# A change to a kernel

A Trainium2 kernel in raw Bass. Each change is traced through the code before it is run; then its result is given, and at the end why.

## The inputs

From the reference program:

~~~python
D_MODEL = 1024
BATCH = 1
SEQ = 128
DEPTH = 2
DEC_BATCH = 1
DEC_SEQ = 128
PAST_LEN = 128
GRID_W = 64
N_EVEN = (DEPTH + 1) // 2
N_ODD = DEPTH // 2
MLA_HEADS = 8
QK_NOPE = 64
QK_ROPE = 32
QK_HEAD = QK_NOPE + QK_ROPE
V_HEAD = 64
Q_LORA = 256
KV_LORA = 128
ROPE_THETA = 10000.0
MLA_WIDTH = MLA_HEADS * V_HEAD
SC_GROUPS = 8
SC_WIDTH = D_MODEL // 2
SC_KERNEL = 3
IN0_WIDTH = Q_LORA + KV_LORA + QK_ROPE + 3 * SC_WIDTH
IN0_SPLITS = (Q_LORA, Q_LORA + KV_LORA, Q_LORA + KV_LORA + QK_ROPE,
              Q_LORA + KV_LORA + QK_ROPE + SC_WIDTH, Q_LORA + KV_LORA + QK_ROPE + 2 * SC_WIDTH)
CONF_KERNEL = 31
D_FF = 2816
N_EXPERTS = 8
TOP_K = 2
D_FF_EXPERT = 3584
Q_BLOCK = 128
EPS = 1e-6
kernel_name = "hybrid_mla_shortconv_conformer_moe_dit_step"
~~~

The reference program's inputs, by name, type and shape:

~~~text
x_prompt: float32 [1, 128, 1024]
x_sample: float32 [1, 128, 1024]
cache_ckv: float32 [1, 1, 128, 128]
cache_kpe: float32 [1, 1, 128, 32]
c: float32 [1, 1024]
c_ctx: float32 [1024]
ada_w: float32 [2, 1024, 6144]
ada_b: float32 [2, 6144]
norm_mix: float32 [2, 1024]
norm_ffn: float32 [2, 1024]
w_in: float32 [1, 1024, 1952]
q_a_norm: float32 [1, 256]
w_qb: float32 [1, 256, 768]
kv_a_norm: float32 [1, 128]
w_kvb: float32 [1, 128, 1024]
q_norm: float32 [1, 96]
k_norm: float32 [1, 96]
w_sc: float32 [1, 3, 512]
w_o: float32 [1, 1024, 1024]
ffn_gu: float32 [1, 1024, 5632]
ffn_down: float32 [1, 2816, 1024]
conv_pw1: float32 [1, 1024, 2048]
conv_pw1_b: float32 [1, 2048]
conv_dw: float32 [1, 31, 1024]
conv_dw_b: float32 [1, 1024]
conv_ln_g: float32 [1, 1024]
conv_ln_b: float32 [1, 1024]
conv_pw2: float32 [1, 1024, 1024]
conv_pw2_b: float32 [1, 1024]
router: float32 [1, 1024, 8]
moe_gu: float32 [1, 8, 1024, 7168]
moe_down: float32 [1, 8, 3584, 1024]
~~~

## The kernel

This version passes the check below. Parts that the changes do not touch are left out, as marked.

~~~python
import concourse.bass as bass
from concourse import mybir
from contextlib import ExitStack
F32 = mybir.dt.float32
F32R = mybir.dt.float32r
I32 = mybir.dt.int32
ALU = mybir.AluOpType
ACT = mybir.ActivationFunctionType
AX = mybir.AxisListType.X
P = 128
D = 1024
KT = D // P
KH = KT // 2
TILES = 2
HEADS, NOPE, ROPE, VH = 8, 64, 32, 64
QK = NOPE + ROPE
# ... lines 17 to 21 left out
D_FF, D_FFE, EXPERTS = 2816, 3584, 8
UNIT = 256
UC = UNIT // P
EPS = 1e-6
SCALE = float(QK) ** -0.5
# ... lines 27 to 31 left out
C_ID, C_BEFORE, C_ONES, C_IOTA = 0, P, 2 * P, 3 * P
# ... lines 33 to 36 left out
C_END = C_SUMB + 2 * P
# ... lines 38 to 56 left out
def plan():
# ... lines 58 to 76 left out
    order.extend([("wo", h, kh) for h in (0, 1) for kh in (0, 1)])
# ... lines 78 to 82 left out
    order.extend([("pw2", h, kh) for h in (0, 1) for kh in (0, 1)])
# ... lines 84 to 86 left out
STREAM = {p: n for n, p in enumerate(ORDER)}
DIRECT = [p for p in ORDER if p[0] == "ada"]
SPLIT = [p for p in ORDER if p[0] != "ada"]
NUM = {p: n for n, p in enumerate(SPLIT)}
DNUM = {p: n for n, p in enumerate(DIRECT)}
N_DENSE = len(ORDER)
N_SPLIT = len(SPLIT)
UNITS_E = D_FFE // UNIT
STREAM_E = ffn_stream(UNITS_E)
NUM_E = {p: n for n, p in enumerate(STREAM_E)}
# ... lines 97 to 102 stand in the diff
def build(nc, t, outs):
    ctx = ExitStack()
    with ctx:
        def sb(name, shape, dt=F32, where=None):
            return (where or ctx).enter_context(nc.sbuf_tensor(name, shape, dt))
        ring = ExitStack()
        raw = sb("raw", [P, RAWS, PIECE], where=ring)
# ... lines 110 to 114 left out
        hidH = sb("hidH", [P, KT, TILES * P], F32R)
        hidL = sb("hidL", [P, KT, TILES * P], F32R)
        gate = sb("gate", [P, TILES, D])
        ph = ExitStack()
        upH = sb("upH", [P, 2, UC, TILES * P], F32R, where=ph)
        upL = sb("upL", [P, 2, UC, TILES * P], F32R, where=ph)
        ph.close()
        ph = ExitStack()
        vTpad = sb("vTpad", [P, SCC, TILES, P + 2], where=ph)
        ph.close()
        sb("up_space", [P, 4 * UC * TILES * P])
        const = sb("const", [P, C_END])
# ... lines 127 to 134 left out
        router_w = sb("router_w", [P, KT, EXPERTS])
        ph = ExitStack()
        z0 = sb("z0", [P, TILES, Z0], where=ph)
        kv_lat = sb("kv_lat", [P, 3, KV_LORA], where=ph)
        kpe_c = sb("kpe_c", [P, ROPE], where=ph)
        kv_gain = sb("kv_gain", [P, KV_LORA], where=ph)
        q_gain = sb("q_gain", [P, QK], where=ph)
        k_gain = sb("k_gain", [P, QK], where=ph)
        vals = sb("vals", [P, 3, HEADS, VH], where=ph)
        qT = sb("qT", [QK, TILES, HEADS, P], where=ph)
        kT = sb("kT", [QK, 3, HEADS, P], where=ph)
        work = sb("work", [P, 3 * HEADS * P], where=ph)
        ph.close()
        ph = ExitStack()
        act = sb("act", [P, 2, TILES, UNIT], where=ph)
        ph.close()
        ph = ExitStack()
        ag = sb("ag", [P, 2, TILES, 512], where=ph)
        uT = sb("uT", [P, KT, TILES, P + 2 * PAD], where=ph)
        sg = sb("sg", [P, UC, TILES, P], where=ph)
        sq = sb("sq", [P, KT, TILES * P], where=ph)
        diag = sb("diag", [P, DIAGS, P], where=ph)
        stat = sb("stat", [P, 2, TILES * P], where=ph)
        pw2_b = sb("pw2_b", [1, D], where=ph)
        ph.close()
# ... lines 160 to 176 stand in the diff
        bank = ctx.enter_context(nc.psum_tensor("bank", [P, 8, 512], F32))
        ident = const[:, C_ID:C_ID + P]
        hid4 = hid[:, :, :].rearrange("p k (t n) -> p k t n", t=TILES)
        xhat = hid[:, :, :].rearrange("p k n -> p (k n)").rearrange("p (t d) -> p t d", t=TILES)
        stage = hid[:, :, :].rearrange("p k n -> p (k n)").rearrange("p (w t n) -> p w t n", w=2, t=TILES)
        gbT = gate[:, :, :].rearrange("p t d -> p (t d)")[:, 0:SCC * TILES * P].rearrange(
# ... lines 183 to 191 left out
        def S(name):
            if name not in sems:
                sems[name] = ctx.enter_context(nc.semaphore(name))
            return sems[name]
# ... lines 196 to 204 left out
        def cat(ap):
            return ap.rearrange("p a b -> p (a b)")
# ... lines 207 to 220 left out
        def width(piece):
# ... lines 222 to 225 left out
            if piece[0] == "win" and piece[1] == 0:
                return KH * Z0
            return PIECE
        def gu_parts(w_gu, ff, u, kh):
            v = w_gu.rearrange("(h k p) n -> h p k n", p=P, k=KH)[kh]
            return v[:, :, u * UNIT:(u + 1) * UNIT], v[:, :, ff + u * UNIT:ff + (u + 1) * UNIT]
        def col_part(w, kh, c0, cw):
            return w.rearrange("(h k p) n -> h p k n", p=P, k=KH)[kh][:, :, c0:c0 + cw]
# ... lines 234 to 237 left out
        def _(sp):
            def load(n, piece):
# ... lines 240 to 248 left out
                if kind in ("ffn", "pw1") and piece[1] != "d":
                    w, ff = (t["ffn_gu"][0], D_FF) if kind == "ffn" else (t["conv_pw1"][0], D)
                    dst = w_slot(raw, slot, (KH, 2, UNIT))
                    g, u = gu_parts(w, ff, piece[2], "ab".index(piece[1]))
                    sp.dma_start(dst[:, :, 0, :], g).then_inc(arrived, 16)
                    sp.dma_start(dst[:, :, 1, :], u).then_inc(arrived, 16)
                    return 32
                if kind == "ffn":
                    dst = w_slot(raw, slot, (UC, D))
                    src = t["ffn_down"][0].rearrange("(u c p) n -> u p c n", p=P, c=UC)[piece[2]]
                elif kind == "ada":
                    (l, c), kh = piece[1], piece[2]
                    dst = w_slot(raw, slot, (KH, 512))
                    src = col_part(t["ada_w"][l], kh, c * 512, 512)
                elif kind == "win":
                    c0, cw = W_CHUNK[piece[1]]
                    dst = w_slot(raw, slot, (KH, cw))
                    src = col_part(t["w_in"][0], piece[2], c0, cw)
                elif kind == "qb":
                    dst = w_slot(raw, slot, (2, HEADS * QK))
                    src = t["w_qb"][0].rearrange("(k p) n -> p k n", p=P)
                elif kind == "kvb":
                    dst = w_slot(raw, slot, (1, D))
                    src = t["w_kvb"][0].rearrange("(k p) n -> p k n", p=P)
                else:
                    w = t["w_o"][0] if kind == "wo" else t["conv_pw2"][0]
                    dst = w_slot(raw, slot, (KH, 512))
                    src = col_part(w, piece[2], piece[1] * 512, 512)
                sp.dma_start(dst, src).then_inc(arrived, 16)
# ... lines 278 to 280 left out
            def expert_load(e, first, i, free):
# ... lines 282 to 285 left out
                if kind == "d":
                    src = t["moe_down"][0].rearrange("e (u c p) n -> e u p c n", p=P, c=UC)
                    sp.dma_start(w_slot(raw, slot, (UC, D)), src[bass.ds(e, 1), u]).then_inc(arrived, 16)
                else:
                    kh = "ab".index(kind)
                    v = t["moe_gu"][0].rearrange("e (h k p) n -> e h p k n", p=P, k=KH)[bass.ds(e, 1), kh]
                    dst = w_slot(raw, slot, (KH, 2, UNIT))
                    c0 = u * UNIT
                    sp.dma_start(dst[:, :, 0, :], v[:, :, :, c0:c0 + UNIT]).then_inc(arrived, 16)
                    sp.dma_start(dst[:, :, 1, :], v[:, :, :, D_FFE + c0:D_FFE + c0 + UNIT]).then_inc(arrived, 16)
            def experts(passes):
# ... lines 297 to 308 left out
                with sp.Fori(1 if lead else 0, EXPERTS) as e:
                    for i in range(PER_E):
                        expert_load(e, first, i,
                                    lambda: sp.wait_ge(S("piece_used"), e * PER_E + (split + i - RAWS + 1)))
# ... lines 313 to 327 left out
        def expert_value(first, i):
# ... lines 329 to 331 left out
            passes = (first - N_DENSE) // (EXPERTS * PER_E)
            return slot_total(slot) + passes * EXPERTS * per + within, per
        @block.gpsimd
        def _(pool):
# ... lines 336 to 341 left out
            def gate_bias(i):
                l, c0 = i // 2, (2 if i % 2 == 0 else 5) * D
                src = t["ada_b"][l:l + 1, c0:c0 + D].partition_broadcast(P)
# ... lines 345 to 348 left out
                for tt in range(TILES):
                    pool.dma_start(gate[:, tt, :], src).then_inc(S("gate_bias"), 16)
# ... lines 351 to 366 left out
        def _(a):
            st = Steps(a)
            a.dma_start(const[:, :], t["table"]).then_inc(S("const_in"), 16)
# ... lines 370 to 379 left out
            for name, src in rows.items():
                a.dma_start(prow[ROWS[name]:ROWS[name] + src.shape[0], 0, :], src).then_inc(S("rows_in"), 16)
            a.dma_start(prow[0:96, 1, :], t["ada_b"].rearrange("l (r f) -> (l r) f", f=P)).then_inc(S("rows_in"), 16)
            for half in range(2):
                src = t["conv_dw"][0].rearrange("j (r f) -> (j r) f", f=P)[half * 124:(half + 1) * 124, :]
                a.dma_start(prow[0:124, 2 + half, :], src).then_inc(S("rows_in"), 16)
# ... lines 386 to 394 left out
            def high_part(n, w=PIECE):
# ... lines 396 to 399 left out
                a.activation(high[:, n % SPLITS, 0:w], raw[:, m % RAWS, 0:w], ACT.Copy).then_inc(S("high_ready"), 1)
# ... lines 401 to 457 left out
            def head_transposes_out(i):
                dst = qT[:, i] if i < 2 else kT[:, i - 2]
# ... lines 460 to 463 left out
            def values_out(i):
                b0 = (4, 0, 2)[i]
                a.wait_ge(S("heads_in"), 3 + i)
                src = cat(bank[:, b0:b0 + 2, :]).rearrange("p (h d) -> p h d", h=HEADS)[:, :, NOPE:]
# ... lines 468 to 524 left out
            for u in range(n_units):
# ... lines 526 to 534 left out
                for v in ([u - 1] if u >= 1 else []) + ([u] if u + 1 == n_units else []):
# ... lines 536 to 538 left out
                    src = bank[:, 6, :].rearrange("p (t c n) -> p c t n", t=TILES, c=UC)
                    st.mark(a.activation(upH[:, v % 2].rearrange("p c (t n) -> p c t n", t=TILES), src, ACT.Copy),
# ... lines 541 to 544 left out
            def glu_gate(u):
# ... lines 546 to 548 left out
                for c in range(UC):
                    k = u * UC + c
                    src = bank[:, 4:6, (UC + c) * P:(UC + c + 1) * P]
                    st.mark(a.activation(sg[:, c], src, ACT.Sigmoid,
# ... lines 553 to 562 left out
            for u in range(4):
# ... lines 564 to 568 left out
                for tt in range(TILES):
                    st.mark(a.activation(ag[:, u % 2, tt, :], bank[:, 2 * (u % 2) + tt, :], ACT.Copy), "ag_ready")
# ... lines 571 to 575 left out
            for k in range(DVE_TILES, KT):
                for j in range(TAPS):
# ... lines 578 to 580 left out
                    st.mark(a.activation(diag[:, i % DIAGS, :], ident, ACT.Copy,
# ... lines 582 to 598 left out
            for tt in range(TILES):
                st.mark(a.activation(hidH[:, :, tt * P:(tt + 1) * P], hid4[:, :, tt, :], ACT.Copy), "hid_high")
            named("pw2", 1, 1)
            def first_expert(kind, u):
# ... lines 603 to 606 left out
                a.activation(high[:, m % SPLITS, :], raw[:, n % RAWS, :], ACT.Copy).then_inc(S("high_ready"), 1)
# ... lines 608 to 611 left out
            first_expert("a", 1)
            for tt in range(TILES):
                a.wait_ge(S("tok_T"), tt + 1)
                st.mark(a.activation(tokH[:, tt, :], cat(bank[:, 2 * tt:2 * tt + 2, :]), ACT.Copy), "tok_high")
            a.wait_ge(S("top2_diff"), 1)
            st.mark(a.activation(small[:, 2:4], small[:, 0:2], ACT.Exp), "top2_exp")
# ... lines 618 to 632 stand in the diff
                    value, per = expert_value(first, i)
                    a.wait_ge(S(f"raw_in{n % RAWS}"), e * per + value)
                    a.wait_ge(S("piece_used"), e * PER_E + (m - SPLITS + 1))
                    a.activation(high[:, m % SPLITS, :], raw[:, n % RAWS, :], ACT.Copy).then_inc(S("high_ready"), 1)
                def silu(e, u):
                    a.wait_ge(S("piece_used"), e * PER_E + (split + NUM_E[("b", u)] + 1))
                    a.activation(eact[:, u % 2, :], bank[:, u % 2, 0:UNIT], ACT.Silu).then_inc(S("e_silu"), 1)
                def act_high(e, w):
                    a.wait_ge(S("e_T"), e * UNITS_E + (ge * UNITS_E + w + 1))
                    if w >= 2:
                        a.wait_ge(S("piece_used"), e * PER_E + (split + NUM_E[("d", w - 2)] + 1))
                    a.activation(upH[:, w % 2, :, 0:P], bank[:, 2 + w % 2, 0:UNIT].rearrange(
                        "p (c n) -> p c n", c=UC), ACT.Copy).then_inc(S("e_high"), 1)
                def parts(e, i0, i1, last=True):
                    for i in range(i0, i1):
                        if i < PER_E:
# ... lines 649 to 670 stand in the diff
                            S("out_high"), 1)
                    if not last:
                        parts(e, PER_E + LEAD - 1, PER_E + LEAD, last)
                        silu(e + 1, 0)
# ... lines 675 to 687 stand in the diff
            with a.If(most > P):
                experts(N_DENSE + EXPERTS * PER_E, N_SPLIT + EXPERTS * PER_E, 1)
        @block.vector
        def _(v):
            st = Steps(v)
# ... lines 693 to 698 left out
            def mean_square(i):
                v.wait_ge(S("sum_sq"), 2 * i + 2)
                st.do(v.tensor_scalar(small[:, 0:2], small[:, 16:18], 1.0 / D, EPS, ALU.mult, ALU.add), "ms_ready")
# ... lines 702 to 706 left out
            def gain_scale(i):
# ... lines 708 to 710 left out
                st.do(v.scalar_tensor_tensor(aff[:, :, :], mod[:, l, 2 * w + 1], 1.0, g, ALU.add, ALU.mult),
                      "aff_ready")
            def modulate_context(i):
                l, w = i // 2, i % 2
                v.wait_ge(S("xhat_T"), i + 1)
                for k in range(KT):
                    st.mark(v.tensor_scalar(hid4[:, k, 0, :], bank[:, k // 4, (k % 4) * P:(k % 4 + 1) * P],
                                            aff[:, k, 0:1], mod[:, l, 2 * w, k, 0:1], ALU.mult, ALU.add),
                            "hid_ctx" if k == KT - 1 else "hid_parts")
            def hidden_low(high_count):
                for tt in range(TILES):
                    v.wait_ge(S("hid_high"), high_count + tt + 1)
                    st.mark(v.tensor_tensor(hidL[:, :, tt * P:(tt + 1) * P], hid4[:, :, tt, :],
                                            hidH[:, :, tt * P:(tt + 1) * P].bitcast(F32), ALU.subtract), "hid_low")
# ... lines 725 to 732 left out
            def mod_out(chunk, b):
                l, c = chunk
                v.wait_ge(S("ada_summed"), ada_n[0])
                dst = mod[:, l, {0: 0, 1: 1, 3: 2, 4: 3}[c // 2], (c % 2) * 4:(c % 2) * 4 + 4, :]
                bias = ada_bT[:, l * 48 + c * 4:l * 48 + c * 4 + 4].unsqueeze(2).to_broadcast([P, 4, 2])
                st.do(v.tensor_tensor(dst, bank[:, b, 0:8].rearrange("p (k c) -> p k c", c=2), bias, ALU.add),
                      "ada_out")
            def gate_out(chunk, b):
                c0 = (chunk[1] % 2) * 512
# ... lines 742 to 744 left out
                for tt in range(TILES):
                    dst = gate[:, tt, c0:c0 + 512]
                    st.do(v.tensor_tensor(dst, bank[:, b + tt, :], dst, ALU.add), "ada_out")
            def residual():
                for tt in range(TILES):
                    st.mark(v.tensor_tensor(xhat[:, tt, :], cat(bank[:, 2 + 2 * tt:4 + 2 * tt, :]), gate[:, tt, :],
                                            ALU.mult), "res_part")
                for tt in range(TILES):
                    v.wait_ge(S("res_part"), st.n["res_part"] - 1 + tt)
                    st.mark(v.tensor_tensor(x[:, tt, :], x[:, tt, :], xhat[:, tt, :], ALU.add), "residual")
# ... lines 755 to 761 left out
            for j, chunk in enumerate(ADA_FIRST):
# ... lines 763 to 809 left out
            def heads_in(i):
                dst = heads_raw[:, i % 2]
                if i >= 2:
                    v.wait_ge(S("heads_T"), 2 * (i - 1))
                if i < 2:
# ... lines 815 to 818 left out
                    src = bank[:, 2 * i:2 * i + 2, 0:4 * QK]
                    st.do(v.tensor_copy(dst.rearrange("p (a h) d -> p a (h d)", a=2), src), "heads_in")
                else:
# ... lines 822 to 827 left out
                    src = cat(bank[:, b0:b0 + 2, :]).rearrange("p (h d) -> p h d", h=HEADS)[:, :, 0:NOPE]
# ... lines 829 to 909 left out
            for c in range(SCC):
                for j in range(3):
                    w = par[:, ROWS["w_sc"] + j * SCC + c:ROWS["w_sc"] + j * SCC + c + 1]
                    src = vTpad[:, c, :, j:j + P]
                    dst = hid4[:, 4 + c, :, :]
# ... lines 915 to 953 left out
            for u in range(n_units):
# ... lines 955 to 967 left out
                for w in ([u - 1] if u >= 1 else []) + ([u] if u + 1 == n_units else []):
                    v.wait_ge(S("ffn_high"), w + 1)
                    src = bank[:, 6, :].rearrange("p (t c n) -> p c t n", t=TILES, c=UC)
# ... lines 971 to 995 left out
            def conv_taps(ks, j0, j1):
                for j in range(j0, j1):
                    for k in ks:
                        dst = hid4[:, k, :, :]
                        src = uT[:, k, :, j:j + P]
# ... lines 1001 to 1044 left out
            st.do(v.tensor_scalar(stat[:, 0, :], bank[:, 1, 0:TILES * P], 1.0 / D, EPS, ALU.mult, ALU.add), "ln_part")
# ... lines 1046 to 1072 left out
            iota8 = const[:, C_IOTA:C_IOTA + EXPERTS].unsqueeze(1).to_broadcast([P, TILES, EXPERTS])
            def wide(c0):
                return small[:, c0:c0 + TILES].unsqueeze(2).to_broadcast([P, TILES, EXPERTS])
            def first_of_max(logits, c_max, c_idx, out):
                st.do(v.tensor_reduce(small[:, c_max:c_max + TILES], r(logits), AX, ALU.max), "route_part")
                st.do(v.tensor_tensor(r(EQ), r(logits), wide(c_max), ALU.is_equal), "route_part")
                st.do(v.scalar_tensor_tensor(r(EQ), r(EQ), -float(EXPERTS), iota8, ALU.mult, ALU.add), "route_part")
                st.do(v.tensor_reduce(small[:, c_idx:c_idx + TILES], r(EQ), AX, ALU.min), "route_part")
                st.do(v.tensor_scalar(small[:, c_idx:c_idx + TILES], small[:, c_idx:c_idx + TILES],
                                      float(EXPERTS), None, ALU.add), "route_part")
                st.do(v.tensor_tensor(r(out), iota8, wide(c_idx), ALU.is_equal), "route_part")
            v.wait_ge(S("logits"), 1)
            st.do(v.tensor_copy(r(LG), bank[:, 6, 0:TILES * EXPERTS].rearrange("p (t e) -> p t e", t=TILES)),
                  "route_part")
            first_of_max(LG, 8, 12, MASK1)
            st.do(v.scalar_tensor_tensor(r(LG2), r(MASK1), -3.0e38, r(LG), ALU.mult, ALU.add), "route_part")
            first_of_max(LG2, 10, 12, MASK2)
            st.do(v.tensor_tensor(small[:, 0:2], small[:, 10:12], small[:, 8:10], ALU.subtract), "top2_diff")
            st.do(v.tensor_tensor(r(M), r(MASK1), r(MASK2), ALU.add), "chosen")
            v.wait_ge(S("top2_exp"), 1)
            st.do(v.tensor_scalar(small[:, 4:6], small[:, 2:4], 1.0, None, ALU.add), "route_part")
# ... lines 1094 to 1097 left out
            st.do(v.tensor_tensor(r(G), r(MASK1), r(MASK2), ALU.add), "route_part")
            st.do(v.tensor_copy(route[:, 0:EXPERTS, 2:4].rearrange("p e t -> p t e"), r(G)), "route_part")
# ... lines 1100 to 1102 left out
            pos = bank[:, 6, 0:TILES * EXPERTS].rearrange("p (t e) -> p t e", t=TILES)
            st.do(v.scalar_tensor_tensor(r(POS), pos, 1.0, r(M), ALU.add, ALU.mult), "route_part")
            st.do(v.tensor_scalar(route[:, 0:EXPERTS, 0:2].rearrange("p e t -> p t e"), r(POS), -1.0, None, ALU.add),
                  "route_part")
            st.do(v.tensor_reduce(small[:, 14:15], bank[:, 6, 16:16 + EXPERTS], AX, ALU.max), "route_part")
            st.do(v.tensor_copy(flag[0:1, 0:1], small[0:1, 14:15]), "flag_ready")
            def tokens_low():
                for tt in range(TILES):
                    v.wait_ge(S("tok_high"), tt + 1)
                    st.mark(v.tensor_tensor(tokL[:, tt, :], cat(bank[:, 2 * tt:2 * tt + 2, :]),
                                            tokH[:, tt, :].bitcast(F32), ALU.subtract), "tok_low")
                v.wait_ge(S("tok_T"), TILES)
                v.wait_ge(S("logits"), 1)
                st.do(v.memset(xhat[:, :, :], 0.0), "y_part")
            def experts(first, split, passes):
                ge = passes * EXPERTS
# ... lines 1119 to 1135 stand in the diff
                    v.wait_ge(S("high_ready"), e * PER_E + (m + 1))
                    v.tensor_tensor(low[:, n % RAWS, :], raw[:, n % RAWS, :],
                                    high[:, m % SPLITS, :].bitcast(F32), ALU.subtract).then_inc(S("low_ready"), 1)
                def up(e, u):
                    v.wait_ge(S("e_silu"), e * UNITS_E + (ge * UNITS_E + u + 1))
                    v.tensor_tensor(eact[:, u % 2, :], eact[:, u % 2, :], bank[:, u % 2, UNIT:2 * UNIT],
                                    ALU.mult).then_inc(S("e_act"), 1)
                def act_low(e, w):
                    v.wait_ge(S("e_high"), e * UNITS_E + (ge * UNITS_E + w + 1))
                    v.tensor_tensor(upL[:, w % 2, :, 0:P],
                                    bank[:, 2 + w % 2, 0:UNIT].rearrange("p (c n) -> p c n", c=UC),
                                    upH[:, w % 2, :, 0:P].bitcast(F32), ALU.subtract).then_inc(S("e_low"), 1)
                def parts(e, i0, i1, last=True):
                    for i in range(i0, i1):
                        if i < PER_E:
# ... lines 1151 to 1162 stand in the diff
                    act_low(e, UNITS_E - 1)
                    parts(e, PER_E + 2, PER_E + LEAD - 1, last)
                    v.tensor_copy(gcol[:, :], route[:, bass.ds(e, 1), :].rearrange("p a b -> p (a b)")
                                  ).then_inc(S("gcol_ready"), 1)
                    for h in range(2):
                        v.wait_ge(S("out_high"), e * 2 + (2 * ge + h + 1))
                        v.tensor_tensor(outL[:, h * 512:(h + 1) * 512], bank[:, 4 + h, :],
                                        outH[:, h * 512:(h + 1) * 512].bitcast(F32), ALU.subtract).then_inc(
                                            S("out_low"), 1)
                    if not last:
                        parts(e, PER_E + LEAD - 1, PER_E + LEAD, last)
                        up(e + 1, 0)
                    v.wait_ge(S("gcol_ready"), e + (ge + 1))
                    for tt in range(TILES):
                        for h in range(2):
                            i = 2 * tt + h
                            ys = xhat[:, tt, h * 512:(h + 1) * 512]
                            v.wait_ge(S("scattered"), e * 4 + (4 * ge + i + 1))
                            v.scalar_tensor_tensor(ys, bank[:, 4 + i, :], gcol[:, 2 + tt:3 + tt], ys, ALU.mult,
                                                   ALU.add).then_inc(S("y_part"), 1)
                    v.wait_ge(S("y_part"), e * 4 + (4 * ge + 5))
                pick_of(0)
                if passes:
                    parts(0, 0, LEAD)
                else:
                    tokens_low()
# ... lines 1189 to 1197 stand in the diff
                experts(N_DENSE + EXPERTS * PER_E, N_SPLIT + EXPERTS * PER_E, 1)
            for tt in range(TILES):
                st.do(v.tensor_tensor(xhat[:, tt, :], xhat[:, tt, :], gate[:, tt, :], ALU.mult), "y_gated")
                st.do(v.tensor_tensor(x[:, tt, :], x[:, tt, :], xhat[:, tt, :], ALU.add),
                      "y_ready" if tt == 1 else "y_gated")
        @block.tensor
        def _(pe):
# ... lines 1205 to 1207 left out
            def mm3(out, xh, xl, wh, wl, start, stop):
                pe.matmul(out, xh, wh, start=start, stop=False)
                pe.matmul(out, xh, wl, start=False, stop=False)
                return pe.matmul(out, xl, wh, start=False, stop=stop)
            ada_n, ada_outs = [0], [0]
            def ada_rows(chunk, b):
                for kh in range(2):
                    m = STREAM[("ada", chunk, kh)]
                    pe.wait_ge(S(f"raw_in{m % RAWS}"), arrived_value(m))
                    for k in range(KH):
                        last = pe.matmul(bank[32 * k:32 * k + 32, b, :], cond[:, kh * KH + k, :],
                                         w_slot(raw, m % RAWS, (KH, 512))[:, k, :], start=kh == 0, stop=kh == 1)
# ... lines 1220 to 1224 left out
            def mod_sum(b):
                ada_n[0] += 1
                pe.wait_ge(S("ada4_ready"), ada_n[0])
                for k in range(4):
                    last = pe.matmul(bank[:, b, 2 * k:2 * k + 2], ada4[:, k * P:(k + 1) * P],
                                     const[:, C_SUM2:C_SUM2 + 2], start=True, stop=True)
                st.mark(last, "ada_summed")
                ada_outs[0] += 1
            def gate_sum(b):
                ada_n[0] += 1
                pe.wait_ge(S("ada4_ready"), ada_n[0])
                for tt in range(TILES):
                    last = pe.matmul(bank[:, b + tt, :], const[:, C_SUMB + tt * P:C_SUMB + (tt + 1) * P],
# ... lines 1238 to 1240 left out
            def transpose_x(i):
                pe.wait_ge(S("xhat_ready"), 2 * i + 2)
                for tt in range(TILES):
                    for k in range(KT):
                        last = pe.transpose(bank[:, 2 * tt + k // 4, (k % 4) * P:(k % 4 + 1) * P],
                                            xhat[:, tt, k * P:(k + 1) * P], ident)
                st.mark(last, "xhat_T")
            def linear(pieces, cw, out_bank):
                for kh, piece in enumerate(pieces):
                    n = NUM[piece]
                    taken(n)
                    for k in range(KH):
                        kk = kh * KH + k
                        for tt in range(TILES):
                            sl = slice(tt * P, (tt + 1) * P)
                            last = mm3(bank[:, out_bank(tt), 0:cw], hidH[:, kk, sl], hidL[:, kk, sl],
                                       w_slot(high, n % SPLITS, (KH, cw))[:, k, :],
                                       w_slot(low, low_slot(n), (KH, cw))[:, k, :], kk == 0, kk == KT - 1)
# ... lines 1259 to 1262 left out
            pe.transpose(bank[:, 7, 0:NROWS], prow[0:NROWS, 0, :], ident[0:NROWS, 0:NROWS])
            pe.transpose(bank[:, 6, 0:96], prow[0:96, 1, :], ident[0:96, 0:96])
            for half in range(2):
                last = pe.transpose(bank[:, 6, 96 + half * 124:96 + (half + 1) * 124], prow[0:124, 2 + half, :],
                                    ident[0:124, 0:124])
# ... lines 1268 to 1271 left out
            for j, chunk in enumerate(ADA_FIRST):
# ... lines 1273 to 1382 left out
            for h in range(HEADS):
                for j, src in enumerate((2, 1)):
                    c0 = (h % 2) * 256 + j * P
# ... lines 1386 to 1388 left out
            def prob_T(g):
# ... lines 1390 to 1392 left out
                for m in range(4):
                    if g < 2:
                        src = prob_c[:, 4 * g + m, :]
                    else:
                        hh, j = divmod(4 * (g - 2) + m, 2)
                        src = prob_l[:, hh, j * P:(j + 1) * P]
# ... lines 1399 to 1451 left out
            def gate_up(u, kh, n):
                taken(n)
                for k in range(KH):
                    kk = kh * KH + k
                    for tt in range(TILES):
                        sl = slice(tt * P, (tt + 1) * P)
                        last = mm3(bank[:, tt, :], hidH[:, kk, sl], hidL[:, kk, sl],
                                   w_slot(high, n % SPLITS, (KH, 512))[:, k, :],
                                   w_slot(low, low_slot(n), (KH, 512))[:, k, :], kk == 0, kk == KT - 1)
                last.then_inc(S("piece_used"), 1)
# ... lines 1462 to 1515 left out
            for u in range(4):
                if u >= 2:
                    pe.wait_ge(S("ag_ready"), TILES * (u - 1))
                for kh in range(2):
                    n = NUM[("pw1", "ab"[kh], u)]
                    taken(n)
                    for k in range(KH):
                        kk = kh * KH + k
# ... lines 1524 to 1576 left out
            for k in range(KT):
                last = pe.matmul(bank[:, 0, 0:TILES * P], const[:, C_ONES:C_ONES + P], hid[:, k, :],
# ... lines 1579 to 1581 left out
            for k in range(KT):
                last = pe.matmul(bank[:, 1, 0:TILES * P], const[:, C_ONES:C_ONES + P], sq[:, k, :],
# ... lines 1584 to 1587 left out
            for tt in range(TILES):
                for h in range(2):
                    pe.matmul(bank[:, 2 + 2 * tt + h, :], const[0:1, C_ONES:C_ONES + P],
                              pw2_b[0:1, h * 512:(h + 1) * 512], start=True, stop=False)
            pe.wait_ge(S("hid_low"), 12)
            for h in range(2):
                for kh in range(2):
                    n = NUM[("pw2", h, kh)]
                    taken(n)
                    for k in range(KH):
                        kk = kh * KH + k
                        for tt in range(TILES):
                            sl = slice(tt * P, (tt + 1) * P)
                            last = mm3(bank[:, 2 + 2 * tt + h, :], hidH[:, kk, sl], hidL[:, kk, sl],
                                       w_slot(high, n % SPLITS, (KH, 512))[:, k, :],
                                       w_slot(low, low_slot(n), (KH, 512))[:, k, :], False, kk == KT - 1)
# ... lines 1604 to 1612 left out
            for tt in range(TILES):
                for k in range(KT):
                    last = pe.matmul(bank[:, 6, tt * EXPERTS:(tt + 1) * EXPERTS], hid[:, k, tt * P:(tt + 1) * P],
                                     router_w[:, k, :], start=k == 0, stop=k == KT - 1)
            st.mark(last, "logits")
            for tt in range(TILES):
                for k in range(KT):
                    last = pe.transpose(bank[:, 2 * tt + k // 4, (k % 4) * P:(k % 4 + 1) * P],
                                        hid[:, k, tt * P:(tt + 1) * P], ident)
# ... lines 1622 to 1624 left out
            before = const[:, C_BEFORE:C_BEFORE + P]
            ones = const[:, C_ONES:C_ONES + P]
            pe.matmul(bank[:, 6, 0:EXPERTS], before, rt[:, M, 0], start=True, stop=True)
            pe.matmul(bank[:, 6, EXPERTS:2 * EXPERTS], ones, rt[:, M, 0], start=True, stop=False)
            pe.matmul(bank[:, 6, EXPERTS:2 * EXPERTS], before, rt[:, M, 1], start=False, stop=True)
            pe.matmul(bank[:, 6, 2 * EXPERTS:3 * EXPERTS], ones, rt[:, M, 0], start=True, stop=False)
            st.mark(pe.matmul(bank[:, 6, 2 * EXPERTS:3 * EXPERTS], ones, rt[:, M, 1], start=False, stop=True),
                    "slots")
            ada_read()
            gate_sum(4)
            pe.wait_ge(S("flag_ready"), 1)
# ... lines 1636 to 1669 stand in the diff
                        pe.wait_ge(S("e_low"), e * UNITS_E + (ge * UNITS_E + u - 1))
                    for c in range(UC):
                        last = pe.transpose(bank[:, 2 + u % 2, c * P:(c + 1) * P],
                                            eact[:, u % 2, c * P:(c + 1) * P], ident)
                    last.then_inc(S("e_T"), 1)
                def e_down(e, u):
                    m = split + NUM_E[("d", u)]
                    ready(e, m)
                    pe.wait_ge(S("e_low"), e * UNITS_E + (ge * UNITS_E + u + 1))
                    for c in range(UC):
                        for h in range(2):
                            last = mm3(bank[:, 4 + h, :], upH[:, u % 2, c, 0:P], upL[:, u % 2, c, 0:P],
                                       w_slot(high, m % SPLITS, (UC, D))[:, c, h * 512:(h + 1) * 512],
# ... lines 1683 to 1726 stand in the diff
                experts(N_DENSE + EXPERTS * PER_E, N_SPLIT + EXPERTS * PER_E, 1)
NAMES = ["x_prompt", "x_sample", "cache_ckv", "cache_kpe", "c", "c_ctx", "ada_w", "ada_b", "norm_mix", "norm_ffn",
         "w_in", "q_a_norm", "w_qb", "kv_a_norm", "w_kvb", "q_norm", "k_norm", "w_sc", "w_o", "ffn_gu", "ffn_down",
         "conv_pw1", "conv_pw1_b", "conv_dw", "conv_dw_b", "conv_ln_g", "conv_ln_b", "conv_pw2", "conv_pw2_b",
         "router", "moe_gu", "moe_down"]
def constants():
# ... lines 1733 to 1738 left out
    c[:, C_IOTA:C_IOTA + P] = i[None, :]
# ... lines 1740 to 1742 left out
    for axis, pos in enumerate((i // grid_w, i % grid_w)):
# ... lines 1744 to 1754 left out
def kernel(**inputs):
# ... lines 1756 to 1763 left out
    outs = [nc.dram_tensor(f"out{i}", s, F32, kind="ExternalOutput").ap() for i, s in enumerate(shapes)]
# ... lines 1765 to 1767 left out
~~~

## The check

Each version is built for the chip and then run in the instruction-level simulator with its race detector on. The run must end, and the outputs must be finite and agree with the reference within bounds. A version can fail by a data race, a semaphore race, a deadlock, NaN or inf, wrong values, a read of memory that it has not written, or a refusal by the build. The simulator fills memory that was never written with NaN and refuses most reads of bytes that still belong to an earlier tile.

## Change 1, to the kernel above

~~~diff
--- before.py
+++ after.py
@@ -97,6 +97,7 @@
 PER_E = len(STREAM_E)
 assert PER_E % RAWS == 0 and PER_E % SPLITS == 0
 LEAD = 6
+PAIR = 2
 def ahead(u):
     return 3 * u + 4 if u else LEAD
 W_CHUNK = {0: (0, Z0), 1: (Z0, SC), 2: (Z0 + SC, SC), 3: (Z0 + 2 * SC, SC)}
@@ -160,17 +161,15 @@
         ph = ExitStack()
         tokH = sb("tokH", [P, TILES, D], F32R, where=ph)
         tokL = sb("tokL", [P, TILES, D], F32R, where=ph)
-        slotH = sb("slotH", [P, KT, P], F32R, where=ph)
-        slotL = sb("slotL", [P, KT, P], F32R, where=ph)
         outH = sb("outH", [P, D], F32R, where=ph)
         outL = sb("outL", [P, D], F32R, where=ph)
         eact = sb("eact", [P, 2, UNIT], where=ph)
-        pick = sb("pick", [P, TILES, P], where=ph)
-        pickR = sb("pickR", [P, TILES, P], F32R, where=ph)
-        backR = sb("backR", [P, TILES, P], F32R, where=ph)
+        pick = sb("pick", [P, TILES, PAIR * P], where=ph)
+        pickR = sb("pickR", [P, TILES, PAIR * P], F32R, where=ph)
+        backR = sb("backR", [P, PAIR, TILES, P], F32R, where=ph)
         route = sb("route", [P, EXPERTS, 4], where=ph)
         rt = sb("rt", [P, 16, TILES, EXPERTS], where=ph)
-        ecol = sb("ecol", [P, 4], where=ph)
+        ecol = sb("ecol", [P, PAIR, 4], where=ph)
         gcol = sb("gcol", [P, 4], where=ph)
         flag = sb("flag", [1, 1], I32, where=ph)
         ph.close()
@@ -618,15 +617,14 @@
             def experts(first, split, passes):
                 ge = passes * EXPERTS
                 def picked(e):
-                    a.wait_ge(S("pick_ready"), e + (ge + 1))
-                    a.activation(pickR[:, :, :], pick[:, :, :], ACT.Copy).then_inc(S("pickR_ready"), 1)
-                def gather_out(e):
-                    for part, dst in enumerate((slotH, slotL)):
-                        for kh in range(2):
-                            i = 2 * part + kh
-                            a.wait_ge(S("gathered"), e * 4 + (4 * ge + i + 1))
-                            a.activation(cat(dst[:, kh * KH:(kh + 1) * KH, :]), bank[:, (6, 0)[part] + kh, :],
-                                         ACT.Copy).then_inc(S("slot_ready"), 1)
+                    a.wait_ge(S("pick_ready"), e + (ge + PAIR))
+                    a.activation(pickR[:, :, :], pick[:, :, :], ACT.Copy).then_inc(S("pickR_ready"), PAIR)
+                def gather_out(e, part):
+                    dst = (hidH, hidL)[part]
+                    for q in range(4):
+                        a.wait_ge(S("gathered"), e * 4 + (4 * ge + 4 * part + q + 1))
+                        a.activation(cat(dst[:, 2 * q:2 * q + 2, :]), bank[:, (6, 7, 0, 1)[q], :],
+                                     ACT.Copy).then_inc(S("slot_ready"), 1)
                 def part(e, kind, u):
                     i = NUM_E[(kind, u)]
                     n, m = first + i, split + i
@@ -649,22 +647,25 @@
                             part(e, *STREAM_E[i])
                         elif not last:
                             part(e + 1, *STREAM_E[i - PER_E])
-                def body(e, last):
+                def body(e, which, last):
                     for u in range(1, UNITS_E):
                         parts(e, ahead(u - 1), ahead(u), last)
                         silu(e, u)
                         act_high(e, u - 1)
-                        if u == 5:
-                            a.wait_ge(S("back_T"), e + (ge + 1))
-                            a.activation(cat(backR[:, :, :]), bank[:, 6, 0:TILES * P], ACT.Copy).then_inc(
-                                S("back_ready"), 1)
-                        if u == 7 and not last:
+                        if u == 5 and which == 0:
+                            a.wait_ge(S("back_T"), e + (ge + PAIR))
+                            a.activation(backR[:, :, :, :].rearrange("p w t n -> p (w t n)"), bank[:, 6, :],
+                                         ACT.Copy).then_inc(S("back_ready"), PAIR)
+                        if u == 7 and which == 1 and not last:
                             picked(e + 1)
                     parts(e, ahead(UNITS_E - 1), PER_E + 2, last)
                     act_high(e, UNITS_E - 1)
-                    if not last:
-                        gather_out(e + 1)
-                    parts(e, PER_E + 2, PER_E + LEAD - 1, last)
+                    if which == 1 and not last:
+                        gather_out(e + 1, 0)
+                    parts(e, PER_E + 2, PER_E + LEAD - 2, last)
+                    if which == 1 and not last:
+                        gather_out(e + 1, 1)
+                    parts(e, PER_E + LEAD - 2, PER_E + LEAD - 1, last)
                     for h in range(2):
                         a.wait_ge(S("piece_used"), e * PER_E + (split + PER_E))
                         a.activation(outH[:, h * 512:(h + 1) * 512], bank[:, 4 + h, :], ACT.Copy).then_inc(
@@ -675,13 +676,16 @@
                 if passes:
                     parts(0, 0, LEAD)
                 picked(0)
-                gather_out(0)
+                gather_out(0, 0)
+                gather_out(0, 1)
                 if not passes:
                     parts(0, 3, LEAD)
                 silu(0, 0)
-                with a.Fori(0, EXPERTS - 1) as e:
-                    body(e, False)
-                body(EXPERTS - 1, True)
+                with a.Fori(0, EXPERTS - PAIR - 1, PAIR) as e:
+                    body(e, 0, False)
+                    body(e + 1, 1, False)
+                body(EXPERTS - 2, 0, False)
+                body(EXPERTS - 1, 1, True)
             experts(N_DENSE, N_SPLIT, 0)
             a.wait_ge(S("flag_ready"), 1)
             most = a.value_load(flag[0:1, 0:1], min_val=0, max_val=TILES * P)
@@ -1119,17 +1123,18 @@
                 def pick_of(e):
                     def count(m):
                         return e * 3 + (3 * ge + m)
-                    v.tensor_copy(ecol[:, :], route[:, bass.ds(e, 1), :].rearrange("p a b -> p (a b)")
-                                  ).then_inc(S("ecol_ready"), 1)
+                    v.tensor_copy(ecol[:, :, :], route[:, bass.ds(e, PAIR), :]).then_inc(S("ecol_ready"), 1)
                     v.wait_ge(S("ecol_ready"), count(1))
-                    v.tensor_scalar(ecol[:, 0:2], ecol[:, 0:2], -float(passes * P), None, ALU.add).then_inc(
-                        S("ecol_ready"), 1)
-                    v.wait_ge(S("ecol_ready"), count(2))
-                    v.tensor_scalar(pick[:, 0, :], const[:, C_IOTA:C_IOTA + P], ecol[:, 0:1], None,
-                                    ALU.is_equal).then_inc(S("ecol_ready"), 1)
-                    v.tensor_scalar(pick[:, 1, :], const[:, C_IOTA:C_IOTA + P], ecol[:, 1:2], None,
-                                    ALU.is_equal).then_inc(S("pick_ready"), 1)
-                    v.wait_ge(S("pick_ready"), e + (ge + 1))
+                    v.tensor_scalar(ecol[:, :, 0:2], ecol[:, :, 0:2], -float(passes * P), None, ALU.add).then_inc(
+                        S("ecol_ready"), 2)
+                    v.wait_ge(S("ecol_ready"), count(3))
+                    for w in range(PAIR):
+                        for tt in range(TILES):
+                            last = w == PAIR - 1 and tt == TILES - 1
+                            v.tensor_scalar(pick[:, tt, w * P:(w + 1) * P], const[:, C_IOTA:C_IOTA + P],
+                                            ecol[:, w, tt:tt + 1], None, ALU.is_equal).then_inc(
+                                                S("pick_ready" if last else "ecol_ready"), PAIR if last else 1)
+                    v.wait_ge(S("pick_ready"), e + (ge + PAIR))
                 def part(e, kind, u):
                     i = NUM_E[(kind, u)]
                     n, m = first + i, split + i
@@ -1151,12 +1156,12 @@
                             part(e, *STREAM_E[i])
                         elif not last:
                             part(e + 1, *STREAM_E[i - PER_E])
-                def body(e, last):
+                def body(e, which, last):
                     for u in range(1, UNITS_E):
                         parts(e, ahead(u - 1), ahead(u), last)
                         up(e, u)
                         act_low(e, u - 1)
-                        if u == 5 and not last:
+                        if u == 5 and which == 1 and not last:
                             v.wait_ge(S("back_T"), e + (ge + 1))
                             pick_of(e + 1)
                     parts(e, ahead(UNITS_E - 1), PER_E + 2, last)
@@ -1189,9 +1194,11 @@
                     gate_out(ADA_GATE[3][1], 4)
                     parts(0, 3, LEAD)
                 up(0, 0)
-                with v.Fori(0, EXPERTS - 1) as e:
-                    body(e, False)
-                body(EXPERTS - 1, True)
+                with v.Fori(0, EXPERTS - PAIR - 1, PAIR) as e:
+                    body(e, 0, False)
+                    body(e + 1, 1, False)
+                body(EXPERTS - 2, 0, False)
+                body(EXPERTS - 1, 1, True)
             experts(N_DENSE, N_SPLIT, 0)
             most = v.value_load(flag[0:1, 0:1], min_val=0, max_val=TILES * P)
             with v.If(most > P):
@@ -1636,34 +1643,38 @@
             pe.wait_ge(S("ada4_ready"), ada_n[0])
             def experts(first, split, passes):
                 ge = passes * EXPERTS
-                def gather(e):
-                    pe.wait_ge(S("pickR_ready"), e + (ge + 1))
-                    for part, src in enumerate((tokH, tokL)):
+                def gather(e, part):
+                    src = (tokH, tokL)[part]
+                    if part:
+                        pe.wait_ge(S("tok_low"), TILES)
+                    else:
+                        pe.wait_ge(S("pickR_ready"), e + (ge + PAIR))
+                    for q in range(4):
                         if part:
-                            pe.wait_ge(S("tok_low"), TILES)
-                        for kh in range(2):
-                            for k in range(KH):
-                                kk = kh * KH + k
-                                for tt in range(TILES):
-                                    last = pe.matmul(bank[:, (6, 0)[part] + kh, k * P:(k + 1) * P],
-                                                     src[:, tt, kk * P:(kk + 1) * P], pickR[:, tt, :],
-                                                     start=tt == 0, stop=tt == TILES - 1)
-                            last.then_inc(S("gathered"), 1)
+                            pe.wait_ge(S("slot_ready"), e * 4 + (4 * ge + q + 1))
+                        for k in range(2):
+                            kk = 2 * q + k
+                            for tt in range(TILES):
+                                last = pe.matmul(bank[:, (6, 7, 0, 1)[q], k * PAIR * P:(k + 1) * PAIR * P],
+                                                 src[:, tt, kk * P:(kk + 1) * P], pickR[:, tt, :],
+                                                 start=tt == 0, stop=tt == TILES - 1)
+                        last.then_inc(S("gathered"), 1)
                 def ready(e, m):
                     pe.wait_ge(S("low_ready"), e * PER_E + (m + 1))
-                def gate_up(e, u):
+                def gate_up(e, u, which):
                     for kh, kind in enumerate("ab"):
                         m = split + NUM_E[(kind, u)]
                         ready(e, m)
                         for k in range(KH):
                             kk = kh * KH + k
-                            last = mm3(bank[:, u % 2, :], slotH[:, kk, :], slotL[:, kk, :],
+                            last = mm3(bank[:, u % 2, :], hidH[:, kk, which * P:(which + 1) * P], hidL[:, kk, which * P:(which + 1) * P],
                                        w_slot(high, m % SPLITS, (KH, 512))[:, k, :],
                                        w_slot(low, low_slot(m), (KH, 512))[:, k, :], kk == 0, kk == KT - 1)
                         last.then_inc(S("piece_used"), 1)
-                def gate_up_first(e):
-                    pe.wait_ge(S("slot_ready"), e * 4 + (4 * ge + 4))
-                    gate_up(e, 0)
+                def gate_up_first(e, which):
+                    if not which:
+                        pe.wait_ge(S("slot_ready"), e * 4 + (4 * ge + 4 * PAIR))
+                    gate_up(e, 0, which)
                 def e_T(e, u):
                     pe.wait_ge(S("e_act"), e * UNITS_E + (ge * UNITS_E + u + 1))
                     if u >= 2:
@@ -1683,44 +1694,51 @@
                                        w_slot(low, low_slot(m), (UC, D))[:, c, h * 512:(h + 1) * 512],
                                        u == 0 and c == 0, u == UNITS_E - 1 and c == UC - 1)
                     last.then_inc(S("piece_used"), 1)
-                def body(e, last_expert):
+                def body(e, which, last_expert):
                     for u in range(1, UNITS_E):
-                        gate_up(e, u)
+                        gate_up(e, u, which)
                         e_T(e, u - 1)
                         if u == 2:
                             pe.wait_ge(S("y_part"), e * 4 + (4 * ge + 1))
                         if u >= 2:
                             e_down(e, u - 2)
-                        if u == 3:
-                            for tt in range(TILES):
-                                last = pe.transpose(bank[:, 6, tt * P:(tt + 1) * P], pick[:, tt, :], ident)
-                            last.then_inc(S("back_T"), 1)
+                        if u == 3 and not which:
+                            for w in range(PAIR):
+                                for tt in range(TILES):
+                                    c0 = (w * TILES + tt) * P
+                                    last = pe.transpose(bank[:, 6, c0:c0 + P], pick[:, tt, w * P:(w + 1) * P], ident)
+                            last.then_inc(S("back_T"), PAIR)
                     e_T(e, UNITS_E - 1)
-                    if not last_expert:
-                        pe.wait_ge(S("back_ready"), e + (ge + 1))
-                        gather(e + 1)
+                    if which and not last_expert:
+                        gather(e + 1, 0)
                     e_down(e, UNITS_E - 2)
+                    if which and not last_expert:
+                        gather(e + 1, 1)
                     e_down(e, UNITS_E - 1)
                     if not last_expert:
-                        gate_up_first(e + 1)
-                    pe.wait_ge(S("back_ready"), e + (ge + 1))
+                        gate_up_first(e + 1, 1 - which)
+                    if not which:
+                        pe.wait_ge(S("back_ready"), e + (ge + PAIR))
                     pe.wait_ge(S("out_low"), e * 2 + (2 * ge + 2))
                     for tt in range(TILES):
                         for h in range(2):
                             b = 4 + 2 * tt + h
-                            pe.matmul(bank[:, b, :], backR[:, tt, :], outH[:, h * 512:(h + 1) * 512],
+                            pe.matmul(bank[:, b, :], backR[:, which, tt, :], outH[:, h * 512:(h + 1) * 512],
                                       start=True, stop=False)
-                            pe.matmul(bank[:, b, :], backR[:, tt, :], outL[:, h * 512:(h + 1) * 512],
+                            pe.matmul(bank[:, b, :], backR[:, which, tt, :], outL[:, h * 512:(h + 1) * 512],
                                       start=False, stop=True).then_inc(S("scattered"), 1)
                 if passes:
                     pe.wait_ge(S("y_part"), 4 * ge + 1)
-                gather(0)
+                gather(0, 0)
+                gather(0, 1)
                 if not passes:
                     ada_read()
-                gate_up_first(0)
-                with pe.Fori(0, EXPERTS - 1) as e:
-                    body(e, False)
-                body(EXPERTS - 1, True)
+                gate_up_first(0, 0)
+                with pe.Fori(0, EXPERTS - PAIR - 1, PAIR) as e:
+                    body(e, 0, False)
+                    body(e + 1, 1, False)
+                body(EXPERTS - 2, 0, False)
+                body(EXPERTS - 1, 1, True)
             experts(N_DENSE, N_SPLIT, 0)
             most = pe.value_load(flag[0:1, 0:1], min_val=0, max_val=TILES * P)
             with pe.If(most > P):
~~~

### Trace

1. Hunks, in order.
 - `PAIR = 2` is new.
 - Allocations: `slotH`/`slotL` go. `pick`, `pickR`, `backR` double, and `ecol` becomes [P, 2, 4].
 - ScalarE: `picked` counts by PAIR. `gather_out(e, part)` copies banks 6, 7, 0, 1 into `hidH` or `hidL`.
 - ScalarE `body`: `backR` is copied at u == 5 of which 0, `picked` moves to u == 7 of which 1, and gather-outs are in two parts. Loop step is 2.
 - VectorE: `pick_of` fills four pick blocks. It is called at u == 5 of which 1, and the loop steps by 2.
 - TensorE: `gather(e, part)` uses banks (6, 7, 0, 1) for both parts. `gate_up` reads `hidH`/`hidL` columns by `which`. Back transposes, scatter, waits and loops are paired.

2. Loop coverage. `Fori(0, EXPERTS - PAIR - 1, PAIR)` is (0, 5, 2), so e = 0, 2, 4, with bodies 0 to 5. The tail runs bodies 6 and 7. `pick_of` receives 2, 4, 6, and `bass.ds(6, 2)` ends at 8, the size of `route`. In bounds.

3. Space and address overlap. Removed: 2 × 8 × 128 × 4 = 8192 bytes. Added: 3 × 1024 + 16 bytes. The phase shrinks. `rt`, `route` and `pick` move down over bytes of earlier phases such as `sq`, `diag` or `stat`. VectorE first writes `rt` after `wait_ge(S("logits"), 1)`, and the router matmuls follow the convolution and pw2 on TensorE, so those uses are past. Every new tensor is written in full before reading: `pick` blocks by four `tensor_scalar`, `pickR` by `picked`, `backR` by the bank 6 copy.

4. `ecol_ready`. Per pair: 1 from the copy, 2 from the subtraction, 1 from each of three picks, 6 in all. `count(1)` = 3e + 1 and `count(3)` = 3e + 3. At e = 0 these are 1 and 3; at e = 2, 7 and 9; at e = 6, 19 and 21. The second pass starts at 24. Each wait needs all earlier increments, all from VectorE. The last pick adds 2 to `pick_ready`, so the totals are 2, 4, 6, 8 against waits e + 2. Could an increment of 2 be refused? The Trainium skill says compute semaphores count by 1 in its summary, but no printed line shows a builder limit. This leaves a small doubt.

5. Reuse of `pick`. `pick_of(e + 1)` in odd body e waits `back_T >= e + ge + 1`. For e = 1 that is 2, exactly the PAIR increment from body 0's transposes. TensorE reached those after the gather that waited on `pickR_ready`, so ScalarE had also read `pick`. The same chain protects `pickR`, because the pair's gathers precede `back_T`. For e = 3 the wait is 4. Closed.

6. `hidH`/`hidL` as slots. pw2 is the last printed user, reading them on TensorE. ScalarE writes `hidH` only after `gathered >= 1`, attached to a matmul after pw2, and the skill's TensorE page says matmuls complete in program order. VectorE's reads of `hidH` for `hidL` precede TensorE's `hid_low` wait of 12. Widths agree: `2 * q:2 * q + 2` is 2 × 256 = 512 columns, one bank. Later pairs overwrite them after `e_T(e, 13)`, when all of that expert's gate/up matmuls have been issued ahead of the gather. Closed.

7. `gathered` and `slot_ready`. Eight per pair each. Part 0 waits `gathered` at 4e + 1 to 4e + 4, part 1 at 4e + 5 to 4e + 8. TensorE part 1 waits `slot_ready` 4e + q + 1, thus the part 0 bank q has been copied. `gate_up_first` at even e waits 4e + 8. For e = 6 the final count is 32. These agree.

8. Can the split gather deadlock? TensorE part 0 needs `pickR_ready`, raised at u == 7 of the same odd body. Part 1 waits for part 0's copies, which ScalarE makes before `parts(e, PER_E + 2, PER_E + LEAD - 2, last)`. If those parts wait for pieces, TensorE can still run `e_down(12)`, part 1 and `e_down(13)` without ScalarE's part 1 copies. No cycle appears.

9. Banks in the steady state. Banks 6 and 7 last held the previous scatter. `y_part >= e * 4 + (4 * ge + 1)` at u == 2 covers its reads. The back transposes' bank 6 was read by ScalarE, and TensorE waits `back_ready` at e + 2 at the end of the even body. Banks 0 and 1 held gate/up of u = 12 and 13; `e_T(e, 13)` waited `e_act` for `up(13)`. So gather(e + 1, 0) may write all four banks. The `backR[:, which]` reads have the same `back_ready` behind them.

10. Banks at the first gather, pass 0. Before the experts, TensorE transposes tokens into `bank[:, 2 * tt + k // 4, ...]`, banks 0 to 3. Two engines read them: ScalarE for `tokH` and VectorE in `tokens_low`, `tokL[:, tt, :], cat(bank[:, 2 * tt:2 * tt + 2, :])`. For tt = 0 that is banks 0 and 1.
 The removed gather put part 0 in banks 6 and 7. It waited `tok_low >= TILES` before part 1 touched banks 0 and 1, so that wait protected both `tokL` and the banks.
 Now part 0 waits only `pickR_ready >= 2`; q = 0 and q = 1 write banks 6 and 7, then q = 2 writes bank 0 and q = 3 bank 1, with no further wait. Is the VectorE read ordered before that?

11. Test on VectorE's order: `pick_of(0)` comes first, then in the not-passes branch `tokens_low()`. `pick_ready` therefore rises before either `tokL` subtraction. ScalarE's `picked(0)` waits only for `pick_ready`, copies and raises `pickR_ready`. ScalarE's own `tok_high` copies are earlier in its queue and VectorE's end wait in `pick_of` concerns only picks. Nothing in the chain contains `tok_low`.

12. Other TensorE waits in front. `flag_ready` is raised before `pick_of(0)`. The final `ada4_ready` wait uses the same `ada_n[0]` that `gate_sum(4)` already waited for before `flag_ready`, so it adds no later event. Its producer is left out, but it cannot carry a new count here. The `tok_low` wait stands in gather(0, 1), after the writes. The part 0 writes to banks 0 and 1 are hence unordered with VectorE's read of them for `tokL[:, 0, :]`.

13. Size of the window. After `pick_ready`, VectorE starts a 1024-element PSUM subtraction, while ScalarE copies `pickR` and TensorE runs 8 matmuls of 256 columns before bank 0. Those may be close in time, but no semaphore orders them. If TensorE is early, `tokL` is wrong too; on the chip, the skill's PSUM page makes simultaneous access to one bank and quadrant a collision error. In pass 1 `tokL` is already complete, so the fault belongs to the first gather of pass 0.

14. Weighing. Counts, loop bounds, slot reuse and steady-state banks agree. The first fault met is the missing order between VectorE's reads of banks 0 and 1 in `tokens_low` and the part 0 gather writes. It is present on every schedule as a missing edge. Wrong values would be a later consequence, and refusal of an increment of 2 is only a weak possibility. The forecast is a data race on PSUM banks 0 and 1 at gather(0, 0).

Verdict before the run: it fails with a data race (chance of passing: 5 in 100).

### Result

The version failed with a data race.

~~~text
PsumBankConflict: PSUM bank conflict (core 0): PE WRITE(bank) and the earlier DVE READ(bank) both use PSUM bank 0, partitions 0-31, and nothing orders them: the earlier instruction is DVE instruction #524 and engine PE is only synchronized with DVE instructions through #523.
Prior Instruction I-5673 : DVE TensorTensor wait:S[tok_high]>=1 out=[dt.float32r@tokL_set:[[2048, 128], [1, 1024]]] in=[dt.float32@bank_set:[[4096, 128], [1, 1024]], dt.float32@tokH_set:[[2048, 128], [1, 1024]]] op=AluOpType.subtract  update:S[tok_low]++1
Current Instruction I-10098 :  PE Matmult out=[dt.float32@bank_set:[[4096, 128], [1, 256]]] in=[dt.float32r@pickR_set:[[512, 128], [1, 256]], dt.float32r@tokH_set+512:[[2048, 128], [1, 128]]] start_tensor_calc=True stop_tensor_calc=False tile_size=(128, 128) tile_position=(0, 0) 
~~~

## Trying a fix

Step 10 found it: PE's bank 0 write is the q = 2 matmul of gather(0, 0), and the earlier DVE #524 is the first tokens_low subtraction, which raises tok_low; PE is synchronized only through #523. Part 0 also needs the tok_low wait.

~~~diff
--- before.py
+++ after.py
@@ -1646,7 +1646,6 @@
                 def gather(e, part):
                     src = (tokH, tokL)[part]
-                    if part:
-                        pe.wait_ge(S("tok_low"), TILES)
-                    else:
+                    pe.wait_ge(S("tok_low"), TILES)
+                    if not part:
                         pe.wait_ge(S("pickR_ready"), e + (ge + PAIR))
                     for q in range(4):
~~~

Both subtractions now precede every gather write, so banks 0 and 1 are free, along with the rest of the token banks. VectorE reaches tokens_low after pick_of(0) and needs only tok_high, raised by ScalarE before picked(0), so no cycle forms. No count or space changes, and later gathers find tok_low already at TILES. The remaining risk is a second fault in left-out slot lines or the overlaid buffers; the printed pair counts agree. Chance of passing: 88 in 100.

The patched version passed the check.

The pass confirms that the `tok_low` wait in front of part 0 removes the conflict without a deadlock; the patched version was not run on a chip. It cures the fault, with more order than needed: q = 0 and q = 1 write only banks 6 and 7, so they lose their overlap with the subtractions. The paired gather stays whole. A wait before q = 2 of part 0 would be narrower.

## Why change 1 failed

The deciding rule comes from the Trainium skill's PSUM page: accesses by two engines to one bank and quadrant must be ordered, reads against writes included. In the passing kernel `pe.wait_ge(S("tok_low"), TILES)` stood before part 1, then the only part using banks 0 and 1, so it guarded both the banks and `tokL`.

A chip would be exposed too: overlap raises `PSUM_COLLISION` with wrong reads, and an early write corrupts `tokL`. Whether the two accesses would meet on a chip was not measured.

The trace in hindsight. The forecast was right. Steps 10 to 12 decided it, and they hold. The recount agrees: 8 matmuls before bank 0, 6 increments of `ecol_ready` per pair, 32 of `gathered` after four pairs. Step 4's doubt about increments of 2 is settled for the build and the simulator, since the patched version keeps them and passed. Step 8's finding of no cycle agrees with that pass. Step 12 mentioned a left-out producer but needed only the equal count of `ada_n[0]`.

To carry over. When a change redirects writes to other PSUM banks, list the last reads and writes of each new bank by the other engines, especially for the first trip before the loop, and check that a wait, direct or through a chain, orders them before the first write to that bank, not only before a later part.
